# A change to a kernel

A Trainium2 kernel in Tile. Each change is traced through the code before it is run; then its result is given, and at the end why.

## The inputs

From the reference program:

~~~python
D_MODEL = 1024
BATCH = 1
SEQ = 1024
DEPTH = 1
DEC_BATCH = 8
DEC_SEQ = 8
PAST_LEN = 4096
PAGE_SIZE = 128
GDN_DK = 128
GDN_DV = 128
GDN_HEADS = D_MODEL // GDN_DV
GDN_KEY_DIM = GDN_HEADS * GDN_DK
GDN_VAL_DIM = GDN_HEADS * GDN_DV
CONV_WIDTH = 4
CONV_DIM = 2 * GDN_KEY_DIM + GDN_VAL_DIM
GDN_CHUNK = 64
SWA_HD = 64
SWA_HEADS = D_MODEL // SWA_HD
SWA_KV_HEADS = SWA_HEADS // 4
SWA_GROUP = SWA_HEADS // SWA_KV_HEADS
SWA_Q_DIM = SWA_HEADS * SWA_HD
SWA_KV_DIM = SWA_KV_HEADS * SWA_HD
WINDOW = 128
D_FF = 4 * D_MODEL
PLE_DIM = 256
EPS = 1e-6
IN_DIM = CONV_DIM + GDN_VAL_DIM + 2 * GDN_HEADS + SWA_Q_DIM + 2 * SWA_KV_DIM + 2 * D_MODEL
kernel_name = 'hybrid_gdn_swa_decoder_step'
_drawn_inputs = setup_inputs
def setup_inputs(seed: int = 0) -> dict:
    key = jax.random.key(seed)
    ks = jax.random.split(key, 32)
    f32 = jnp.float32
    nrm = lambda k, shape, s: jax.random.normal(k, shape, f32) * s
    dt = jnp.exp(jax.random.uniform(ks[10], (DEPTH, GDN_HEADS), f32, np.log(1e-3), np.log(1e-1)))
    return {
        'x_prompt': nrm(ks[0], (BATCH, SEQ, D_MODEL), 1.0),
        'x_sample': nrm(ks[1], (DEC_BATCH, DEC_SEQ, D_MODEL), 1.0),
        'cache_conv': nrm(ks[2], (DEPTH, DEC_BATCH, CONV_WIDTH - 1, CONV_DIM), 1.0),
        'state_gdn': nrm(ks[3], (DEPTH, DEC_BATCH, GDN_HEADS, GDN_DK, GDN_DV), 0.1),
        'cache_swa_k': nrm(ks[4], (DEPTH, DEC_BATCH, WINDOW, SWA_KV_HEADS, SWA_HD), 1.0),
        'cache_swa_v': nrm(ks[5], (DEPTH, DEC_BATCH, WINDOW, SWA_KV_HEADS, SWA_HD), 1.0),
        'p_prompt': nrm(ks[6], (DEPTH, BATCH, SEQ, PLE_DIM), 1.0),
        'p_sample': nrm(ks[7], (DEPTH, DEC_BATCH, DEC_SEQ, PLE_DIM), 1.0),
        'norm_mix': 1.0 + nrm(ks[8], (DEPTH, D_MODEL), 0.1),
        'w_in': nrm(ks[9], (DEPTH, D_MODEL, IN_DIM), D_MODEL ** -0.5),
        'conv_w': nrm(ks[11], (DEPTH, CONV_WIDTH, CONV_DIM), 0.5),
        'a_log': jnp.log(jax.random.uniform(ks[12], (DEPTH, GDN_HEADS), f32, 1.0, 16.0)),
        'dt_bias': dt + jnp.log(-jnp.expm1(-dt)),
        'gdn_norm': 1.0 + nrm(ks[13], (DEPTH, GDN_DV), 0.1),
        'q_norm': 1.0 + nrm(ks[14], (DEPTH, SWA_HD), 0.1),
        'k_norm': 1.0 + nrm(ks[15], (DEPTH, SWA_HD), 0.1),
        'attn_sinks': nrm(ks[16], (DEPTH, SWA_HEADS), 0.5),
        'w_out': nrm(ks[17], (DEPTH, D_MODEL, D_MODEL), D_MODEL ** -0.5),
        'norm_ffn': 1.0 + nrm(ks[18], (DEPTH, D_MODEL), 0.1),
        'w_up': nrm(ks[19], (DEPTH, D_MODEL, D_FF), D_MODEL ** -0.5),
        'w_down': nrm(ks[20], (DEPTH, D_FF, D_MODEL), D_FF ** -0.5),
        'norm_ple': 1.0 + nrm(ks[21], (DEPTH, D_MODEL), 0.1),
        'w_ple_gate': nrm(ks[22], (DEPTH, D_MODEL, D_MODEL), D_MODEL ** -0.5),
        'w_ple_proj': nrm(ks[23], (DEPTH, PLE_DIM, D_MODEL), PLE_DIM ** -0.5),
    }
def setup_inputs(seed=0):
    import zlib
    import numpy as np
    out = dict(_drawn_inputs(seed))
    spreads = {}
    factors = {'q_norm': 4.546, 'attn_sinks': 12.356, 'norm_ple': 4.475}
    for name, (base, spread) in spreads.items():
        noise = np.random.default_rng([zlib.crc32(name.encode()), seed]).standard_normal(out[name].shape)
        drawn = base * np.exp(spread * noise) if base else spread * noise
        out[name] = __import__('jax').numpy.asarray(drawn.astype(out[name].dtype))
    for name, factor in factors.items():
        out[name] = (out[name] * factor).astype(out[name].dtype)
    return out
~~~

## The kernel

This version passes the check below. Parts that the changes do not touch are left out, as marked.

~~~python
from contextlib import ExitStack
import numpy as np
import concourse.bass as bass
import concourse.tile as tile
from concourse import mybir
from concourse._compat import with_exitstack
F32 = mybir.dt.float32
F32R = mybir.dt.float32r
AF = mybir.ActivationFunctionType
ALU = mybir.AluOpType
AX = mybir.AxisListType
PSUM = bass.MemoryType.PSUM
DRAM = bass.MemoryType.DRAM
P = 128
NP = 1024
NS = 64
T = NP + NS
NB = 8
KT = 8
H = 8
CH = ((0, 384), (384, 384), (768, 320))
RAWW = 3 + NP + NB * 11
CONVW = RAWW - 3
EPS = 1e-6
NEG = -1e30
NUP = 32
MS = 72
# ... lines 28 to 32 left out
def hybrid_layer(ctx: ExitStack, tc: tile.TileContext, d):
    nc = tc.nc
    act = nc.scalar.activation
    tt = nc.vector.tensor_tensor
    ts = nc.vector.tensor_scalar
    stt = nc.vector.scalar_tensor_tensor
    mm = nc.tensor.matmul
    dma = nc.sync.dma_start
    cp = ctx.enter_context(tc.tile_pool(name="cp", bufs=1))
    wp = ctx.enter_context(tc.tile_pool(name="wp", bufs=2))
    xp = ctx.enter_context(tc.tile_pool(name="xp", bufs=8))
    sm = ctx.enter_context(tc.tile_pool(name="sm", bufs=2))
    dr = ctx.enter_context(tc.tile_pool(name="dr", bufs=1, space=DRAM))
    pg = ctx.enter_context(tc.tile_pool(name="pg", bufs=3, space=PSUM))
# ... lines 47 to 49 left out
    def pool(stack, name, bufs=1, **kw):
        return stack.enter_context(tc.tile_pool(name=name, bufs=bufs, reuse_waits="tile", **kw))
# ... lines 52 to 58 left out
    def const(name, shape):
        t = cp.tile(shape, F32, name=name, tag=name)
        late.append((t, d[name]))
        return t
    cst = const("cst", [P, 5, P])
    ident, tri, half, ones, maskq = (cst[:, i] for i in range(5))
# ... lines 65 to 71 stand in the diff
    self32 = const("sel32", [P, 4])
    vec = cp.tile([P, 32], F32, name="vec")
    late.append((vec, d["vec"].broadcast_to([P, 32])))
    alog, dtb, sinks = vec[:, 0:8], vec[:, 8:16], vec[:, 16:32]
    pwr = cp.tile([P, 64], F32, name="pwr")
    nc.vector.memset(pwr, -0.5)
    sel = cp.tile([P, 4], F32R, name="sel")
    gn05, qn8 = cp.tile([P, 1], F32, name="gn05"), cp.tile([P, 1], F32, name="qn8")
    nsink = cp.tile([P, 16], F32, name="nsink")
    def load_constants():
        for t, src in late:
            dma(t, src)
        act(sel, self32, AF.Copy)
        ts(out=gn05, in0=par[:, 24:25], scalar1=0.5, scalar2=None, op0=ALU.mult)
# ... lines 86 to 92 stand in the diff
        if b == NUP // 4 - 1:
            ple_order = len(order)
            order += [(d["wpp"][u], 1024) for u in range(2)]
        order += [(d["wdn"][b, u], 1024) for u in range(4)]
    order += [(d["wpg"][f], 1024) for f in range(KT)]
    wst = dict(raw=[], split=[], used=0, narrow=None)
    def w_load():
        if len(wst["raw"]) < len(order):
            src, n = order[len(wst["raw"])]
            raw = wp.tile([P, 1024], F32, name="wr", tag="wr", bufs=3)
            dma(raw[:, :n], src)
            wst["raw"].append((raw, n))
    def w_split():
        i = len(wst["split"])
        if i < len(order):
            raw, n = wst["raw"][i]
            if n == 128:
                hi, lo = wst["narrow"], None
                rv = raw[:, :n].rearrange("p (k m) -> p k m", m=16)
                both = hi.rearrange("p (k m) -> p k m", m=32)
                hv, lv = both[:, :, 0:16], both[:, :, 16:32]
            else:
                if 0 <= i - ple_order < 2:
                    hi, lo = (xp.tile([P, T], F32R, name=z, tag=t)[:, :1024] for z, t in (("wph", "xh"), ("wpl", "xl")))
                else:
                    hi = wp.tile([P, 1024], F32R, name="wh", tag="wh")
# ... lines 119 to 125 stand in the diff
        wst["used"] += 1
        while len(wst["raw"]) < min(i + 3, len(order)):
            w_load()
        while len(wst["split"]) < min(i + 2, len(order)):
            w_split()
        return wst["split"][i]
    def gemm(wcol, M, rhs, evac, inter=False):
        for _ in gemm_steps(wcol, M, rhs, evac, inter):
            pass
    side = []
    def flush():
        while side:
            side.pop(0)()
    def gemm_steps(wcol, M, rhs, evac, inter=False):
        n = len(rhs)
        def part(ps, k, c0, w):
            a, b = wcol(k)
            h, l = rhs[k]
            mm(ps[:M, :w], a, h[:, c0 : c0 + w], start=(k == 0), stop=False)
            mm(ps[:M, :w], a, l[:, c0 : c0 + w], start=False, stop=False)
            mm(ps[:M, :w], b, h[:, c0 : c0 + w], start=False, stop=(k == n - 1))
            if side:
                side.pop(0)()
        def bank():
            return pg.tile([P, 512], F32, name="ps", tag="ps")
# ... lines 151 to 158 left out
        for c0, w in CH:
# ... lines 160 to 164 left out
    def tile_steps(rhs, evac, M=P, inter=False):
        hi, lo = next_w()
        yield from gemm_steps(lambda k: (hi[:, k * M : k * M + M], lo[:, k * M : k * M + M]), M, rhs, evac, inter)
    def gemm_tile(rhs, evac, M=P, inter=False):
        for _ in tile_steps(rhs, evac, M, inter):
            pass
    def split_scaled(src, hi, lo, scale):
        act(hi, src, AF.Copy, scale=scale)
        stt(out=lo, in0=src, scalar=scale, in1=hi.bitcast(F32), op0=ALU.mult, op1=ALU.subtract)
    def col_rsqrt(sqs, selcols, M, mul, add, rb, np_):
        rows = rb[:M]
# ... lines 176 to 181 left out
        for c0, w in CH:
            sq = sqs(c0, w)
            hi = np_.tile([P, 384], F32R, name="nhi", tag="nhi", bufs=2)[:, :w]
            lo = np_.tile([P, 384], F32R, name="nlo", tag="nlo", bufs=2)[:, :w]
            act(hi, sq, AF.Copy)
            nc.gpsimd.tensor_tensor(lo, sq, hi.bitcast(F32), ALU.subtract)
            yield
            if prev:
                total(*prev)
            prev = (c0, w, hi, lo)
        yield
        total(*prev)
        n = 64 * M
        comp = sm.tile([P, 17], F32, name="comp", tag="comp")
        dma(comp[:n], rows)
        nc.gpsimd.tensor_scalar(out=comp[:n], in0=comp[:n], scalar1=mul, scalar2=add, op0=ALU.mult, op1=ALU.add)
        nc.gpsimd.tensor_tensor(comp[:n], comp[:n], pwr[:n, :17], ALU.pow)
        dd = dr.tile([M, T], F32, name="rsd", tag=f"rsd{M}", bufs=3)
        dma(dd.rearrange("m (p s) -> (m p) s", s=17), comp[:n])
# ... lines 201 to 210 stand in the diff
            mm(ps[:m, c : c + 1], acc[:, c * P : c * P + m], ones[:, 0:1], start=True, stop=True)
        for m, cs in ((P, slice(0, full)), (w - full * P, slice(full, n))):
            if m:
                ts(out=comp[:m, cs], in0=ps[:m, cs], scalar1=mul, scalar2=add, op0=ALU.mult, op1=ALU.add)
                nc.gpsimd.tensor_tensor(comp[:m, cs], comp[:m, cs], pwr[:m, cs], ALU.pow)
        ps = pst()
        for c in range(n):
            m = min(P, w - c * P)
# ... lines 219 to 226 stand in the diff
            rsqrt_pe(acc[:, c0 : c0 + w], c0, w, mul, add, rb, np_)
    def squares(src, np_):
        def f(c0, w):
            t = np_.tile([P, 384], F32, name="nsq", tag="nsq", bufs=2)[:, :w]
            act(t, src[:, c0 : c0 + w], AF.Square)
            return t
        return f
    xs = [(xp.tile([P, T], F32R, name="xh", tag="xh"), xp.tile([P, T], F32R, name="xl", tag="xl")) for _ in range(KT)]
    ectx = ctx.enter_context(ExitStack())
# ... lines 236 to 256 stand in the diff
        yield from tile_steps(xs, conv_raw(f, raw))
        return conv_rest(f, raw, cvp, dst)
    def conv_rest(f, raw, cvp, dst):
        rs = raw[:, 3 + NP :].rearrange("p (b t) -> p b t", t=11)
        nc.gpsimd.tensor_copy(cstate[:, f, 0:3], raw[:, NP : NP + 3])
        nc.gpsimd.tensor_copy(cstate[:, f, 3:27].rearrange("p (b t) -> p b t", t=3), rs[:, :, 8:11])
        c = cvp.tile([P, RAWW], F32, name="cacc", tag="cacc", bufs=2)
        cc = c[:, :CONVW]
        act(cc, raw[:, 0:CONVW], AF.Copy, scale=cw[:, f, 0:1])
        for j in range(1, 4):
            stt(out=cc, in0=raw[:, j : j + CONVW], scalar=cw[:, f, j : j + 1], in1=cc, op0=ALU.mult, op1=ALU.add)
        th = raw
        act(th[:, :CONVW], cc, AF.Tanh, scale=0.5)
        v = lambda z: z[:, NP + 3 : RAWW].rearrange("p (b t) -> p b t", t=11)[:, :, 0:8]
        if callable(dst):
            dst = dst()
        if dst is None:
            sg = cvp.tile([P, NS], F32, name="sg", tag="sg", bufs=2)
            stt(out=sg.rearrange("p (b t) -> p b t", t=8), in0=v(th), scalar=1.0, in1=v(c), op0=ALU.add, op1=ALU.mult)
            stt(out=c[:, :NP], in0=th[:, :NP], scalar=1.0, in1=c[:, :NP], op0=ALU.add, op1=ALU.mult)
            return c, sg
# ... lines 278 to 346 stand in the diff
        small(n, 64) for n in ("gc", "ngc", "egl", "ekd", "emid", "gex", "nre", "wsc", "egls"))
    gcs, ngcs, ekds, gexs, nres = (small(n, 8, NS) for n in ("gcs", "ngcs", "ekds", "gexs", "nres"))
    beta, betas = small("beta", 64), small("betas", 8, NS)
    xts = small("xts", H * NS + MS - NS)
# ... lines 351 to 353 left out
    qs = mp.tile([64, NB, 4, 4, 8], F32, name="qs")
# ... lines 355 to 357 left out
    rq, rqs = mp.tile([P, 8, 2, 8], F32, name="rq"), mp.tile([P, NB], F32, name="rqs")
    kctx = ctx.enter_context(ExitStack())
    sv = pool(kctx, "sv")
    k1 = kctx.enter_context(ExitStack())
    kp = pool(k1, "kp", 2)
    def tmp(name, n, parts=P):
# ... lines 364 to 380 stand in the diff
        e, s, s2, q = (lg4[:ntok, i, :n] for i in range(4))
        stt(out=e, in0=a, scalar=-1.0, in1=a, op0=ALU.mult, op1=ALU.min)
        act(e, e, AF.Exp)
        ts(out=s, in0=e, scalar1=2.0, scalar2=None, op0=ALU.add)
        nc.vector.reciprocal(s, s)
        tt(s, s, e, ALU.mult)
        tt(s2, s, s, ALU.mult)
        ts(out=q, in0=s2, scalar1=1.0 / 17, scalar2=None, op0=ALU.mult)
        for k in (15, 13, 11, 9, 7, 5, 3):
            stt(out=q, in0=q, scalar=1.0 / k, in1=s2, op0=ALU.add, op1=ALU.mult)
        stt(out=q, in0=q, scalar=1.0, in1=s, op0=ALU.add, op1=ALU.mult)
        ts(out=a, in0=a, scalar1=0.0, scalar2=None, op0=ALU.max)
        stt(out=a, in0=q, scalar=2.0, in1=a, op0=ALU.mult, op1=ALU.add)
        g = tmp("g" + sfx, n, ntok)
        stt(out=v3(g), in0=v3(a), scalar=-1.0, in1=bc(ea), op0=ALU.mult, op1=ALU.mult)
        return g
# ... lines 397 to 406 stand in the diff
    mm(pc[:, 128:192], half, g, start=True, stop=True)
    act(gc, pc[:, 0:64], AF.Copy)
    ts(out=ngc, in0=gc, scalar1=-1.0, scalar2=None, op0=ALU.mult)
    act(egl, pc[:, 64:128], AF.Exp)
    tt(ekd, pc[:, 64:128], gc, ALU.subtract)
    act(ekd, ekd, AF.Exp)
    act(gex, gc, AF.Exp)
    tt(emid[0:64], pc[0:64, 128:192], gc[0:64], ALU.subtract)
    stt(out=emid[64:128], in0=pc[64:128, 128:192], scalar=-1.0, in1=gc[64:128], op0=ALU.mult, op1=ALU.add)
# ... lines 416 to 418 left out
    tt(gbs.rearrange("p (h b) -> p h b", b=NB), gs[:, :, None].broadcast_to([NS, H, NB]),
       bsel[:, None, :].broadcast_to([NS, H, NB]), ALU.mult)
    mm(pc[:NS, 0:8], tris, gs, start=True, stop=True)
    mm(pc[:NS, 8:16], blks, gs, start=True, stop=True)
# ... lines 423 to 431 left out
    pt = pst()
# ... lines 433 to 455 left out
    def tok_major(src, samp, dst, scale, then=None):
# ... lines 457 to 464 left out
        pt = pst()
# ... lines 466 to 476 left out
    def key_rows(h, kT):
        dma(kTd[h], kT[:, :T])
        E = kp.tile([P, T], F32, name="E", tag="E")
# ... lines 480 to 502 left out
    def key_products(h, kT, E):
        kk = kp.tile([P, 8, P], F32, name="kk", tag="kk", bufs=1)
        for hf in range(2):
            ps = psc()
            for c in range(4):
                o = (hf * 4 + c) * P
                mm(ps[:, c * P : c * P + P], kT[:, o : o + P], kT[:, o : o + P], start=True, stop=True)
            tt(kk[:, hf * 4 : hf * 4 + 4].rearrange("p c f -> p (c f)"), ps, E[:, hf * 512 : hf * 512 + 512], ALU.mult)
            act(kk[64:128, hf * 4 : hf * 4 + 4, 0:64], ps[64:128].rearrange("p (c f) -> p c f", f=P)[:, :, 0:64], AF.Copy)
        for hf in range(2):
            r = slice(hf * 64, hf * 64 + 64)
            dma(kkL[hf, h].rearrange("c j i -> j c i"), kk[r, :, r])
        dma(kkB[h], kk[64:128, :, 0:64])
        if h % 4 == 3:
            for hf in range(2):
                o = hf * 64 + (h - 3) * 8
                dma(LT[o : o + 32], kkL[hf, h - 3 : h + 1].rearrange("h c j i -> (h c) j i"))
        ps = pst()
        mm(ps[:MS, :NS], kT[:, NP : NP + MS], kT[:, NP:T], start=True, stop=True)
        act(kks[:, h * NS : h * NS + NS], ps[:NS, :NS], AF.Copy)
    feat = []
    def feature_steps():
        t = ep.tile([P, T], F32, name="tg", tag="tg")
        feat.append(t)
        yield from tile_steps(xs, evac_to(t))
    def key_tile():
        kT = kp.tile([P, NP + MS], F32, name="kT", tag="kT")
        nc.gpsimd.memset(kT[:, T:], 0.0)
# ... lines 531 to 546 stand in the diff
        except StopIteration as e:
            kT = e.value
    k1.close()
    xd = dr.tile([64, 64, 64], F32, name="xd")
    xtd = dr.tile([P, 64, 64], F32, name="xtd")
    xsd = dr.tile([NS, 8, 8], F32, name="xsd")
    kksd = dr.tile([NS, H, 8], F32, name="kksd")
    def prep_sample(L, rk):
        gl, bl = gbsol[:, 0:8], gbsol[:, 8:16]
        ts(out=rk, in0=L.rearrange("p i j -> p (i j)")[:, 0:64:9], scalar1=4 * EPS, scalar2=None, op0=ALU.add)
        nc.gpsimd.tensor_tensor(rk, rk, pwr[:NS, 0:8], ALU.pow)
        yield
        br = sv.tile([P, 8], F32, name="br8", tag="br8")[:NS]
        stt(out=br, in0=rk, scalar=-1.0, in1=bl, op0=ALU.mult, op1=ALU.mult)
        dec, msk = (sv.tile([P, 64], F32, name=z, tag=z)[:NS].rearrange("p (i j) -> p i j", j=8) for z in ("dec8", "msk8"))
        dma(msk, d["msks"].broadcast_to([NS, 64]).rearrange("p (i j) -> p i j", j=8))
# ... lines 563 to 580 left out
        pt = pst()
# ... lines 582 to 586 left out
        stt(out=br, in0=rk, scalar=-1.0, in1=bsol, op0=ALU.mult, op1=ALU.mult)
        tt(beta, beta, rkt, ALU.mult)
        stt(out=nre, in0=rkt, scalar=-1.0, in1=gex, op0=ALU.mult, op1=ALU.mult)
# ... lines 590 to 604 left out
        for n, _ in enumerate(steps):
# ... lines 606 to 647 left out
        pt = pst()
        nc.tensor.transpose(pt[:NS, 0:8], rr, ident[:8, :8])
        stt(out=nres, in0=pt[:NS, 0:8], scalar=-1.0, in1=gexs, op0=ALU.mult, op1=ALU.mult)
        yield
    def advance(g, n=1):
        for _ in range(n):
# ... lines 654 to 659 left out
    qsd = dr.tile([8, P, NP], F32, name="qsd")
    k2 = kctx.enter_context(ExitStack())
    qp = pool(k2, "qp", 2)
    def head_norm(src, w):
        rb = qp.tile([P, T], F32, name="rb", tag="rb")
        yield from col_rsqrt(squares(src, qp), sel[:, 2:4], 2, 1.0 / 64, EPS, rb, qp)
        stt(out=src, in0=src, scalar=w, in1=rb, op0=ALU.mult, op1=ALU.mult)
# ... lines 667 to 674 left out
    def swa_v(i, vf):
        yield
# ... lines 677 to 682 left out
    def swa_q(j):
        t = qp.tile([P, T], F32, name="qf", tag="qf", bufs=3)
        sqs = []
        def evac(c0, w, ps):
            n = min(w, NP - c0)
            act(t[:, c0 : c0 + n], ps[:, :n], AF.Copy, scale=qn8)
            sq = qp.tile([P, 384], F32, name="qsq", tag="qsq", bufs=4)
            act(sq[:, :n], ps[:, :n], AF.Square)
# ... lines 691 to 698 stand in the diff
            for c0, n, sq in sqs:
                for c in range(n // P):
                    b = c0 // P + c
                    side.append(lambda b=b, s=sq[:, c * P : c * P + P]: mm(ln[:, b * 2 : b * 2 + 2], s, self32[:, 2:4],
# ... lines 703 to 716 stand in the diff
        act(sq, flat, AF.Square)
        ts(out=flat, in0=flat, scalar1=qn8[0:64], scalar2=None, op0=ALU.mult)
        yield
        ln = psc()
        for b in range(NB):
            mm(ln[:, b : b + 1], sq[:, b * P : b * P + P], ones[0:64, 0:1], start=True, stop=True)
        inverse_lengths(rqs, ln[:, :NB])
    running = []
    def step_all():
        for g in list(running):
            try:
                next(g)
# ... lines 729 to 731 left out
    for n in range(10):
        if n < 2:
            t = qp.tile([P, T], F32, name="qf", tag="qf", bufs=3)
            evac, then = evac_to(t), (swa_v if n else swa_k)(1, t)
        else:
            evac, then = swa_q(n - 2)
        for _ in tile_steps(xs, evac):
# ... lines 739 to 750 left out
    sl = pool(sctx, "sl")
    sp = pool(sctx, "sp", 2)
    obs = sl.tile([P, KT, NS], F32, name="obs")
    tgs = sp.tile([P, KT, NS], F32, name="tgs", bufs=1)
    dend = dr.tile([8, 2, NP], F32, name="dend")
    def swa_keys(kv):
        p_ = sl if kv % 2 else sp
        hi = p_.tile([P, NP], F32R, name="khi", tag="khi", bufs=1)
        lo = p_.tile([P, NP], F32R, name="klo", tag="klo", bufs=1)
        raw = lo.bitcast(F32)
        for o in (0, 64):
            dma(raw[o : o + 64], khd[kv])
        act(hi, raw, AF.Copy)
# ... lines 764 to 779 stand in the diff
            self.j = j
            self.qst = swa_queries(j)
            self.keys = pairs[j - 1].keys if j % 2 else swa_keys(j // 2)
            self.tab = sp.tile([P, 2, 2 * P], F32, name="tab", tag="tab")
            dma(self.tab, d["tab"][j])
    pairs, gates = [], []
    def scores(n):
        j, qb = divmod(n, 8)
        p = pairs[j]
        khi, klo = p.keys
        if qb == 0:
            p.nm = sp.tile([P, 2, 8], F32, name="nm", tag="nm")
            p.su = sp.tile([P, 2, 8], F32, name="su", tag="su")
        nk = 2 * P if qb else P
        k0 = (qb - 1) * P if qb else 0
        c0 = 2 * P - nk
# ... lines 796 to 800 left out
        pr = sp.tile([P, 2, 2 * P], F32, name="pr", tag="pr", bufs=3)
# ... lines 802 to 806 left out
        stt(out=nmq, in0=nmq, scalar=-1.0, in1=nsink[:, 2 * j : 2 * j + 2], op0=ALU.mult, op1=ALU.min)
        for e in range(2):
            act(pr[:, e, c0:], pr[:, e, c0:], AF.Exp, bias=p.nm[:, e, qb : qb + 1], accum_out=p.su[:, e, qb : qb + 1])
        p.pr = p.pr + [pr] if qb else [pr]
        if qb == 4 and j < 7:
            pairs.append(Pair(j + 1))
    def spread(n):
        j, qb = divmod(n, 8)
        p = pairs[j]
        pt = pst().rearrange("p (s e n) -> p s e n", s=2, e=2)
# ... lines 817 to 820 left out
        pT = sp.tile([P, 2, 2, P], F32, name="pTs", tag="pTs", bufs=4)
        act(pT[:, s0:], pt[:, s0:], AF.Copy)
        p.pT = p.pT + [pT] if qb else [pT]
# ... lines 824 to 829 left out
    def values(n):
# ... lines 831 to 835 left out
        c0 = (j // 2 % 2) * 64
# ... lines 837 to 841 left out
        tg = gates[j]
# ... lines 843 to 868 left out
    def swa_sample():
# ... lines 870 to 876 left out
        pr = sl.tile([P, 2 * P], F32, name="prs", bufs=1)
        nc.gpsimd.memset(pr[:, P + NS :], 0.0)
        for b in range(NB):
# ... lines 880 to 892 left out
            pk = pr[:, : P + NS]
# ... lines 894 to 906 left out
            pT = sl.tile([P, 2 * P], F32, name="pTsb", tag="pTsb", bufs=1)
# ... lines 908 to 910 left out
            for i in range(2):
                for c, v in enumerate((cv, vss)):
                    for e in range(2):
                        kv = 2 * i + e
                        mm(po[e * 64 : e * 64 + 64, i * 32 : i * 32 + 32], v[:, kv], pT[:, c * P + kv * 32 : c * P + kv * 32 + 32],
# ... lines 916 to 921 left out
            yield
    sample = swa_sample()
    vts = [(sl if i else sp).tile([P, 8, P], F32, name="vt2", tag="vt2", bufs=1) for i in range(2)]
    for i in range(2):
        dma(vts[i], vtd[i].rearrange("p (c f) -> p c f", f=P))
    pairs.append(Pair(0))
    steps = attend()
# ... lines 929 to 935 stand in the diff
            def step(n=n):
                if n >= 6:
                    next(steps, None)
                if n >= 45 and n % 6 == 1:
                    next(sample, None)
            side.append(step)
        gate_tile(j)
    flush()
    for _ in steps:
        pass
    advance(sample, 100)
    stt(out=obs, in0=tgs, scalar=1.0, in1=obs, op0=ALU.add, op1=ALU.mult)
    dma(obd[:, :, NP:T].rearrange("j p t -> p j t"), obs)
    for b in range(NB):
# ... lines 950 to 954 left out
    gp = pool(actx, "gp")
# ... lines 956 to 961 left out
    def gdn_head(h, prev):
        G = lambda name, shape, bufs=1, dt=F32: gp.tile(shape, dt, name=name, tag=name, bufs=bufs)
        hs = slice(h * 8, h * 8 + 8)
        kT = G("gkT", [P, NP + MS], 2)
# ... lines 966 to 986 left out
        qst = conv_steps(h, gp, q)
# ... lines 988 to 990 left out
        for _ in qst:
# ... lines 992 to 1001 left out
        ps = pst()
# ... lines 1003 to 1014 left out
        pt = psn()
        nc.tensor.transpose(pt[:NS, :P], q[:, NP:T], ident)
        act(pt[:NS, :P], pt[:NS, :P], AF.Square, accum_out=ssq[:NS, 8:9])
        for w, cs in ((P, slice(0, 8)), (NS, slice(8, 9))):
            nc.gpsimd.tensor_scalar(out=ssq[:w, cs], in0=ssq[:w, cs], scalar1=EPS * P, scalar2=4 * EPS * EPS * P,
                                    op0=ALU.mult, op1=ALU.add)
        sh = [64, 8, 64]
        nc.gpsimd.tensor_tensor(bl, bl, wsc[64:128, hs][:, :, None].broadcast_to(sh), ALU.mult)
# ... lines 1023 to 1025 left out
        wv = gp.tile([64, 8, 64], F32, name="wv", tag="wv")
        tt(wv, pw[:64].rearrange("p (c n) -> p c n", n=64), wsc[0:64, hs][:, :, None].broadcast_to(sh), ALU.mult)
        pw = pst()
        for c in range(8):
            mm(pw[:64, c * 64 : c * 64 + 64], x11[:, c], wv[:, c], start=True, stop=True)
        tt(xt[0:64, :, 64:128], pw[:64].rearrange("p (c n) -> p c n", n=64),
           beta[0:64, hs][:, :, None].broadcast_to(sh), ALU.mult)
        nc.gpsimd.tensor_tensor(kt, kt, ekd[:, hs][:, :, None].broadcast_to([P, 8, P]), ALU.mult)
# ... lines 1034 to 1045 stand in the diff
            nc.vector.tensor_copy(kq_data[:, :, a], z[:, NP:T].rearrange("p (g j t) -> p g j t", g=2, t=8))
        pq = psc()
        def key_states():
            for j in range(4):
                for g in range(2):
# ... lines 1051 to 1054 left out
        side.append(key_states)
        zst = tile_steps(xs, evac_z)
        for _ in range(2):
            next(zst)
# ... lines 1059 to 1070 left out
            r = gp.tile([P, P], F32, name="rs", tag="rs")
# ... lines 1072 to 1139 left out
        for _ in zst:
# ... lines 1141 to 1167 left out
    def split_mix(m, chunks):
        hi = xp.tile([P, T], F32R, name="mh", tag="xh")
        lo = xp.tile([P, T], F32R, name="ml", tag="xl")
        for c0, w in chunks:
# ... lines 1172 to 1176 left out
        m = gp.tile([P, RAWW if tag in ("raw", "cacc") else T], F32, name=tag, tag=tag, bufs=2)[:, :T]
# ... lines 1178 to 1184 left out
    def B(dt=F32, w=T):
        return tp.tile([P, w], dt, name="B", tag="B", bufs=2)
    hT = [bp.tile([P, T], F32, name=f"h{f}") for f in range(KT)]
    acc = bp.tile([P, T], F32, name="acc")
    def pair(f):
        if f < 5:
            return (bp.tile([P, T], F32R, name=f"ph{f}", tag=f"ph{f}"), bp.tile([P, T], F32R, name=f"pl{f}", tag=f"pl{f}"))
        return xp.tile([P, T], F32R, name="xh", tag="xh"), xp.tile([P, T], F32R, name="xl", tag="xl")
    def next_operand(f, w):
        hi, lo = pair(f)
        split_scaled(hT[f], hi, lo, w[:, f : f + 1])
        sq = B()
# ... lines 1197 to 1201 left out
    for f in range(KT):
        xr = B()
        dma(xr, d["xT"][f])
        def evac(c0, w, ps):
            hc, xc_ = hT[f][:, c0 : c0 + w], xr[:, c0 : c0 + w]
            if f:
                stt(out=hc, in0=ps[:, :w], scalar=0.5, in1=xc_, op0=ALU.mult, op1=ALU.add)
            else:
                act(hc, ps[:, :w], AF.Copy, scale=0.5)
                tt(hc, hc, xc_, ALU.add)
        gemm_tile(ms, evac, inter=(f == 0))
        hs_.append(next_operand(f, n_ffn))
    rb2 = bp.tile([P, T], F32, name="rb2")
    col_rsqrt_pe(acc, 1.0 / 1024, EPS, rb2, tp)
    for blk in range(NUP // 4):
        hid = []
        for j in range(4):
            hi = xp.tile([P, T], F32R, name="uh", tag="xh")
            lo = xp.tile([P, T], F32R, name="ul", tag="xl")
            def evac(c0, w, ps):
                t = tp.tile([P, 384], F32, name="ut", tag="ut")[:, :w]
                s = tp.tile([P, 384], F32, name="us", tag="us", bufs=2)[:, :w]
                stt(out=t, in0=ps[:, :w], scalar=0.0, in1=rb2[:, c0 : c0 + w], op0=ALU.max, op1=ALU.mult)
                act(s, t, AF.Square)
                act(hi[:, c0 : c0 + w], s, AF.Copy)
                tt(lo[:, c0 : c0 + w], s, hi[:, c0 : c0 + w].bitcast(F32), ALU.subtract)
            gemm_tile(hs_, evac, inter=(blk + j == 0))
            hid.append((hi, lo))
        last = blk == NUP // 4 - 1
# ... lines 1231 to 1246 stand in the diff
                    hc = hT[f][:, c0 : c0 + w]
                    tt(hc, hc, ps[:, :w], ALU.add)
                gemm(lambda k: (wh[:, k * 256 + j * P : k * 256 + j * P + P], wl[:, k * 256 + j * P : k * 256 + j * P + P]),
                     P, hid, evac)
                if last:
                    hs_.append(next_operand(f, n_ple))
    def ple(f):
        res = []
        for i, (c0, w) in enumerate(CH):
            ps = pst() if i == 2 else psc()
            for k, (h_, l_) in enumerate(prhs):
# ... lines 1258 to 1261 left out
            res.append(ps)
# ... lines 1263 to 1265 left out
    for f in range(KT):
        pr = dict(zip((c0 for c0, _ in CH), ple(f) if f else first))
        def evac(c0, w, ps):
            t = tp.tile([P, 384], F32, name="ut", tag="ut")[:, :w]
            tt(t, ps[:, :w], rb2[:, c0 : c0 + w], ALU.mult)
            act(t, t, AF.Tanh, scale=0.5)
            stt(out=t, in0=t, scalar=1.0, in1=pr[c0][:, :w], op0=ALU.add, op1=ALU.mult)
            hc = hT[f][:, c0 : c0 + w]
            stt(out=hc, in0=t, scalar=0.5, in1=hc, op0=ALU.mult, op1=ALU.add)
            dma(d["o_y"][f, :, c0 : c0 + w], hc)
        gemm_tile(hs_, evac, inter=(f == 0))
# ... lines 1277 to 1312 left out
def arrange(x_prompt, x_sample, cache_conv, state_gdn, cache_swa_k, cache_swa_v, p_prompt, p_sample, norm_mix, w_in,
            conv_w, a_log, dt_bias, gdn_norm, q_norm, k_norm, attn_sinks, w_out, norm_ffn, w_up, w_down, norm_ple,
            w_ple_gate, w_ple_proj):
    c = np.ascontiguousarray
    cols = lambda a, b: np.concatenate([a.reshape(NP, -1), b.reshape(NS, -1)], 0).T
    def wtiles(w, n):
        K, F = w.shape
        return c(w.reshape(K // P, P, F // n, n).transpose(2, 1, 0, 3)).reshape(F // n, P, (K // P) * n)
    w = w_in[0]
    wl = np.concatenate([w[:, :4096], w[:, 4112:]], 1)
    vecs = lambda v: v[0].reshape(-1, P).T
    dn = w_down[0].reshape(8, 4, P, 4, 256).transpose(0, 3, 2, 1, 4)
    par = np.concatenate([vecs(norm_mix), vecs(norm_ffn), vecs(norm_ple), gdn_norm[0][:, None],
                          np.tile(q_norm[0], 2)[:, None], np.tile(k_norm[0], 2)[:, None]], 1)
    a = dict(
        xT=c(cols(x_prompt, x_sample)).reshape(KT, P, T),
        pT=c(cols(p_prompt[0], p_sample[0])).reshape(2, P, T),
# ... lines 1330 to 1336 stand in the diff
        ck=c(cache_swa_k[0].transpose(0, 3, 2, 1)), cv=c(cache_swa_v[0]),
        ckn=c(cache_swa_k[0].reshape(NB, P, 256)), cvn=c(cache_swa_v[0].reshape(NB, P, 256)),
    )
    a.update(shape_constants())
    return a
OUTS = dict(
    o_y=(KT, P, T), o_conv=(P, 24, 27), o_gp=(H, P, P), o_gs=(H, P, NB, P), o_kp=(2, P, P), o_ks=(2, P, NS),
    o_vp=(P, 2, P), o_vs=(NS, 2, P), o_ksc=(NB, 120, 256), o_vsc=(NB, 120, 256),
)
def results(r):
    c = np.ascontiguousarray
    y = r["o_y"].reshape(1024, T).T
    cs = r["o_conv"].transpose(2, 1, 0).reshape(27, 3072)
    ks = r["o_ks"].reshape(256, NB, 8).transpose(1, 2, 0)
    vs = r["o_vs"].reshape(NB, 8, 256)
# ... lines 1352 to 1370 left out
~~~

## The check

Each version is built for the chip and then run in the instruction-level simulator with its race detector on. The run must end, and the outputs must be finite and agree with the reference within bounds. A version can fail by a data race, a semaphore race, a deadlock, NaN or inf, wrong values, a read of memory that it has not written, or a refusal by the build. The simulator fills memory that was never written with NaN and refuses most reads of bytes that still belong to an earlier tile. Tile gives a tile its slot at its first write; tiles of one tag take their slots in the order in which the code first writes them, while other ready work may be reordered; a deadlock over slots is found when the kernel is built.

## Change 1, to the kernel above

~~~diff
--- before.py
+++ after.py
@@ -65,7 +65,7 @@
     c64 = const("c64", [NS, 200])
     tris, blks, maskqs = (c64[:, i * 64 : i * 64 + 64] for i in range(3))
     bsel = c64[:, 192:200]
-    par = const("par", [P, 27])
+    par = cp.tile([P, 27], F32, name="par", tag="par")
     n_mix, n_ffn, n_ple = par[:, 0:8], par[:, 8:16], par[:, 16:24]
     kn = par[:, 26:27]
     cw = const("cw", [P, 24, 4])
@@ -86,7 +86,7 @@
         ts(out=qn8, in0=par[:, 25:26], scalar1=0.125, scalar2=None, op0=ALU.mult)
         ts(out=nsink, in0=sinks, scalar1=-1.0, scalar2=None, op0=ALU.mult)
     order = [(d["win"][f], 1024) for f in WIN_ORDER]
-    order.insert(2, (d["wba"], 128))
+    order.insert(0, (d["wba"], 128))
     order += [(d["wout"][f], 1024) for f in range(KT)]
     for b in range(NUP // 4):
         order += [(d["wup"][4 * b + j], 1024) for j in range(4)]
@@ -119,7 +119,7 @@
                     lo = wp.tile([P, 1024], F32R, name="wl", tag="wl")
                 rv, hv, lv = raw[:, :n], hi[:, :n], lo[:, :n]
             act(hv, rv, AF.Copy)
-            (nc.gpsimd if i > 1 else nc.vector).tensor_tensor(lv, rv, hv.bitcast(F32), ALU.subtract)
+            (nc.gpsimd if i > 2 else nc.vector).tensor_tensor(lv, rv, hv.bitcast(F32), ALU.subtract)
             wst["split"].append((hi, lo))
     def next_w():
         i = wst["used"]
@@ -201,10 +201,11 @@
         g = P // M
         for m in range(M):
             dma(rb[m * g : m * g + g], dd[m : m + 1, :].broadcast_to([g, T]))
-    def rsqrt_pe(acc, c0, w, mul, add, rb, np_):
+    def rsqrt_pe(acc, c0, w, mul, add, rb, np_, comp=None):
         n = (w + P - 1) // P
         ps = psn()
-        comp = sm.tile([P, 4], F32, name="rcomp", tag="rcomp")
+        if comp is None:
+            comp = sm.tile([P, 4], F32, name="rcomp", tag="rcomp")
         full = w // P
         for c in range(n):
             m = min(P, w - c * P)
@@ -219,8 +220,6 @@
             dg = np_.tile([P, P], F32, name="dg", tag="dg", bufs=2)
             ts(out=dg[:m, :m], in0=ident[:m, :m], scalar1=comp[:m, c : c + 1], scalar2=None, op0=ALU.mult)
             mm(ps[:, c * P : c * P + m], ones[:m], dg[:m, :m], start=True, stop=True)
-        if rb is None:
-            return ps
         act(rb[:, c0 : c0 + w], ps[:, :w], AF.Copy)
     def col_rsqrt_pe(acc, mul, add, rb, np_):
         for c0, w in CH:
@@ -236,21 +235,25 @@
     ep = pool(ectx, "ep", 2, side="right")
     actx = ctx.enter_context(ExitStack())
     lp = pool(actx, "lp")
-    cache = lp.tile([P, 24, NB, 3], F32, name="cache")
     cstate = lp.tile([P, 24, 27], F32, name="cstate")
+    rsb = lp.tile([P, T], F32, name="rsb")
+    rst, rst2 = lp.tile([P, 9], F32, name="rst"), lp.tile([P, 8], F32, name="rst2")
+    def scaled(dst, ps, c0, w):
+        tt(dst, ps, rsb[:, c0 : c0 + w], ALU.mult)
     def evac_to(dst):
         def f(c0, w, ps):
-            act(dst[:, c0 : c0 + w], ps[:, :w], AF.Copy)
+            scaled(dst[:, c0 : c0 + w], ps[:, :w], c0, w)
         return f
     def conv_raw(f, raw):
         rs = raw[:, 3 + NP :].rearrange("p (b t) -> p b t", t=11)
         nc.gpsimd.memset(raw[:, 0:3], 0.0)
-        nc.gpsimd.tensor_copy(rs[:, :, 0:3], cache[:, f])
+        nc.gpsimd.tensor_copy(rs[:, :, 0:3], cstate[:, f, 3:27].rearrange("p (b t) -> p b t", t=3))
         def evac(c0, w, ps):
             n = min(w, NP - c0)
-            act(raw[:, 3 + c0 : 3 + c0 + n], ps[:, :n], AF.Copy)
+            scaled(raw[:, 3 + c0 : 3 + c0 + n], ps[:, :n], c0, n)
             if n < w:
-                act(rs[:, :, 3:11], ps[:, n:w].rearrange("p (b t) -> p b t", t=8), AF.Copy)
+                v = lambda z: z.rearrange("p (b t) -> p b t", t=8)
+                tt(rs[:, :, 3:11], v(ps[:, n:w]), v(rsb[:, NP:T]), ALU.mult)
         return evac
     def conv_steps(f, cvp, dst):
         raw = cvp.tile([P, RAWW], F32, name="raw", tag="raw", bufs=2)
@@ -278,69 +281,60 @@
         stt(out=dst[:, :NP], in0=th[:, :NP], scalar=1.0, in1=c[:, :NP], op0=ALU.add, op1=ALU.mult)
         stt(out=dst[:, NP:T].rearrange("p (b t) -> p b t", t=8), in0=v(th), scalar=1.0, in1=v(c), op0=ALU.add, op1=ALU.mult)
         return dst
-    ba = ep.tile([P, T], F32, name="ba", tag="qraw", bufs=1)[:32]
-    raw0 = [ep.tile([P, RAWW], F32, name="raw0", tag="tg") for _ in range(2)]
+    raw0, ba = (ep.tile([P, RAWW], F32, name=z, tag="tg") for z in ("raw0", "ba"))
+    ba = ba[:32, :T]
     with ExitStack() as st:
         pp = pool(st, "pp", 2)
         wst["narrow"] = pp.tile([P, 256], F32R, name="wn", bufs=1)
         x_in = [pp.tile([P, KT, w], F32, name=f"xc{i}", bufs=1) for i, (_, w) in enumerate(CH)]
-        for i, (c0, w) in enumerate(CH):
-            for k in (0, 4):
-                dma(x_in[i][:, k : k + 4], d["xT"][k : k + 4, :, c0 : c0 + w].rearrange("k p t -> p k t"))
-            if i == 0:
-                load_constants()
+        halves = [(i, k) for i in range(3) for k in (0, 4)]
+        def x_load(i, k):
+            c0, w = CH[i]
+            dma(x_in[i][:, k : k + 4], d["xT"][k : k + 4, :, c0 : c0 + w].rearrange("k p t -> p k t"))
+        x_load(0, 0)
+        dma(par, d["par"])
+        w_load()
+        x_load(0, 4)
+        w_load()
+        load_constants()
+        for n, (i, k) in enumerate(halves[2:]):
+            x_load(i, k)
+            if n == 1:
                 w_load()
-            else:
-                w_load()
-        dma(cache, d["cachec"])
-        def x_norm(i):
+        dma(cstate, d["cachec"])
+        def x_parts(i):
             c0, w = CH[i]
             x = x_in[i]
+            for k in range(KT):
+                hi, lo = (z[:, c0 : c0 + w] for z in xs[k])
+                nk = n_mix[:, k : k + 1]
+                act(hi, x[:, k], AF.Copy, scale=nk)
+                stt(out=lo, in0=x[:, k], scalar=nk, in1=hi.bitcast(F32), op0=ALU.mult, op1=ALU.subtract)
+        def x_roots(i):
+            c0, w = CH[i]
             sq = pp.tile([P, KT, 384], F32, name="xsq", tag="xsq", bufs=2)[:, :, :w]
             for k in (0, 4):
-                act(sq[:, k : k + 4], x[:, k : k + 4], AF.Square)
+                act(sq[:, k : k + 4], x_in[i][:, k : k + 4], AF.Square)
             n = 4
             while n:
                 tt(sq[:, 0:n], sq[:, 0:n], sq[:, n : 2 * n], ALU.add)
                 n //= 2
-            rs = rsqrt_pe(sq[:, 0], c0, w, 1.0 / 1024, EPS, None, pp)
-            yield
+            rsqrt_pe(sq[:, 0], c0, w, 1.0 / 1024, EPS, rsb, pp, rst[:, c0 // P :])
+        def logits(i):
+            c0, w = CH[i]
+            ps = pg.tile([P, 512], F32, name="ps", tag="ps")
             for k in range(KT):
-                hi, lo = (z[:, c0 : c0 + w] for z in xs[k])
-                stt(out=x[:, k], in0=x[:, k], scalar=n_mix[:, k : k + 1], in1=rs[:, :w], op0=ALU.mult, op1=ALU.mult)
-                act(hi, x[:, k], AF.Copy)
-                (nc.vector if k % 4 == 0 else nc.gpsimd).tensor_tensor(lo, x[:, k], hi.bitcast(F32), ALU.subtract)
-            yield
-        n0, n1, n2 = (x_norm(i) for i in range(3))
-        next(n0)
-        w_split()
-        evacs = [conv_raw(8 + h, raw0[h]) for h in range(2)]
-        keys, (wb, _) = [next_w() for _ in range(2)], next_w()
-        next(n0)
-        def turn(i):
-            c0, w = CH[i]
-            c = slice(c0, c0 + w)
-            pk = [pg.tile([P, 512], F32, name="ps", tag="ps") for _ in range(2)]
-            pb = pg.tile([P, 512], F32, name="ps", tag="ps")
-            for k in range(KT):
-                x_h, x_l = (z[:, c] for z in xs[k])
-                for ps, (hi, lo) in zip(pk, keys):
-                    a, b = (z[:, k * P : k * P + P] for z in (hi, lo))
-                    mm(ps[:, :w], a, x_h, start=(k == 0), stop=False)
-                    mm(ps[:, :w], a, x_l, start=False, stop=False)
-                    mm(ps[:, :w], b, x_h, start=False, stop=(k == KT - 1))
-                for j, z in enumerate((x_h, x_l)):
-                    mm(pb[:32, :w], wb[:, k * 32 : k * 32 + 32], z, start=(k + j == 0), stop=(k + j == KT))
-            act(ba[:, c], pb[:32, :w], AF.Copy)
-            for f, ps in zip(evacs, pk):
-                f(c0, w, ps)
-        turn(0)
-        next(n1)
-        next(n1)
-        turn(1)
-        next(n2)
-        next(n2)
-        turn(2)
+                for j, z in enumerate(xs[k]):
+                    mm(ps[:32, :w], wb[:, k * 32 : k * 32 + 32], z[:, c0 : c0 + w], start=(k + j == 0), stop=(k + j == KT))
+            act(ba[:, c0 : c0 + w], ps[:32, :w], AF.Copy)
+        wb, _ = next_w()
+        st8 = tile_steps(xs, conv_raw(8, raw0))
+        for i in range(3):
+            x_parts(i)
+            logits(i)
+            x_roots(i)
+            next(st8)
+        nc.gpsimd.tensor_tensor(rst2, rst[:, 0:8], rst[:, 0:8], ALU.mult)
     def small(name, n, parts=P, **kw):
         return lp.tile([parts, n], F32, name=name, tag=name, **kw)
     gc, ngc, egl, ekd, emid, gex, nre, wsc, egls = (
@@ -364,17 +358,19 @@
         return sv.tile([parts, n], F32, name=name, tag=name)
     ea = tmp("ea", 8)
     act(ea, alog, AF.Exp)
-    def gates_tm(pt, nch, ntok, beta, sfx):
+    def gates_tm(pt, nch, ntok, rt, beta, sfx):
         n = H * nch
         lg = sm.tile([P, 2, 64], F32, name="lg", tag="lg")
         b, a = lg[:ntok, 0, :n], lg[:ntok, 1, :n]
         v3 = lambda z: z.rearrange("p (h c) -> p h c", c=nch)
         bc = lambda z: z[:ntok, :, None].broadcast_to([ntok, H, nch])
         part = lambda o: pt[:, :, o : o + 8].rearrange("p c h -> p h c")
-        nc.vector.tensor_copy(v3(b), part(0))
-        tt(v3(b), part(16), v3(b), ALU.add)
-        tt(v3(a), part(8), bc(dtb), ALU.add)
-        tt(v3(a), part(24), v3(a), ALU.add)
+        rt = rt[:, None, :].broadcast_to([ntok, H, nch])
+        for z, o in ((b, 0), (a, 8)):
+            nc.vector.tensor_copy(v3(z), part(o))
+            tt(v3(z), part(o + 16), v3(z), ALU.add)
+            tt(v3(z), v3(z), rt, ALU.mult)
+        tt(v3(a), v3(a), bc(dtb), ALU.add)
         act(beta, b, AF.Tanh, scale=0.5)
         ts(out=beta, in0=beta, scalar1=1.0, scalar2=0.5, op0=ALU.add, op1=ALU.mult)
         lg4 = sm.tile([P, 4, 64], F32, name="lg4", tag="lg4")
@@ -397,10 +393,10 @@
     pt = pst()
     for c in range(8):
         nc.tensor.transpose(pt[:, c * 32 : c * 32 + 32], ba[:, c * P : c * P + P], ident[:32, :32])
-    g = gates_tm(pt[:, :256].rearrange("p (c f) -> p c f", f=32), 8, P, beta, "")
+    g = gates_tm(pt[:, :256].rearrange("p (c f) -> p c f", f=32), 8, P, rst[:, 0:8], beta, "")
     pt = pst()
     nc.tensor.transpose(pt[:NS, :32], ba[:, NP:T], ident[:32, :32])
-    gs = gates_tm(pt[:NS, :32].rearrange("p (c f) -> p c f", f=32), 1, NS, betas, "s")
+    gs = gates_tm(pt[:NS, :32].rearrange("p (c f) -> p c f", f=32), 1, NS, rst[:NS, 8:9], betas, "s")
     pc = pst()
     mm(pc[:, 0:64], tri, g, start=True, stop=True)
     mm(pc[:, 64:128], ones, g, start=True, stop=True)
@@ -531,16 +527,17 @@
         return kT
     todo = []
     for h in range(H + 2):
-        if h > 1:
+        if h:
             st = conv_steps(8 + h, kp, key_tile) if h < H else feature_steps()
             next(st)
             next(st)
-            key_products(*todo.pop(0))
+            if h > 1:
+                key_products(*todo.pop(0))
             next(st)
         if 0 < h <= H:
             todo.append((h - 1, kT, key_rows(h - 1, kT)))
-        if h < 2:
-            kT = conv_rest(8 + h, raw0[h], kp, key_tile)
+        if h == 0:
+            kT = conv_rest(8, raw0, kp, key_tile)
             continue
         try:
             next(st)
@@ -691,8 +688,8 @@
             sqs.append((c0, n, sq))
             if n < w:
                 for e in range(2):
-                    act(qs[:, :, j // 2, (2 * j) % 4 + e], ps[e * 64 : e * 64 + 64, n:w].rearrange("p (b t) -> p b t", t=8),
-                        AF.Copy)
+                    v = lambda z: z[e * 64 : e * 64 + 64].rearrange("p (b t) -> p b t", t=8)
+                    tt(qs[:, :, j // 2, (2 * j) % 4 + e], v(ps[:, n:w]), v(rsb[:, NP:T]), ALU.mult)
         def then():
             ln = psc()
             dma(qsd[j], t[:, :NP])
@@ -703,14 +700,19 @@
                                                                            start=True, stop=True))
             yield
             flush()
-            inverse_lengths(rq[:, j], ln[:, :16].rearrange("p (b e) -> p e b", e=2))
+            rows = lambda z: z[:, None, 0:8].broadcast_to([P, 2, 8])
+            inverse_lengths(rq[:, j], ln[:, :16].rearrange("p (b e) -> p e b", e=2), rows(rst2), rows(rst))
         return evac, then()
-    def inverse_lengths(dst, sums):
+    def inverse_lengths(dst, sums, r2=None, r1=None):
         n = int(np.prod(dst.shape[1:]))
         act(dst, sums, AF.Copy, scale=1.0 / 64)
         d2 = dst if len(dst.shape) == 2 else dst.rearrange("p e b -> p (e b)")
+        if r1 is not None:
+            nc.gpsimd.tensor_tensor(dst, dst, r2, ALU.mult)
         nc.gpsimd.tensor_scalar(out=d2, in0=d2, scalar1=EPS, scalar2=None, op0=ALU.add)
         nc.gpsimd.tensor_tensor(d2, d2, pwr[:, :n], ALU.pow)
+        if r1 is not None:
+            nc.gpsimd.tensor_tensor(dst, dst, r1, ALU.mult)
     def swa_qs():
         flat = qs.rearrange("p b k g t -> p (b k g t)")
         sq = qp.tile([64, NB * P], F32, name="qf", tag="qf", bufs=3)
@@ -764,16 +766,15 @@
         tt(lo, raw, hi.bitcast(F32), ALU.subtract)
         return hi, lo
     def swa_queries(j):
-        qst = []
-        qf = ep.tile([P, NP], F32, name="qraw", tag="qraw", bufs=1)
-        dma(qf, qsd[j])
-        for e in range(2):
-            s = slice(e * 64, e * 64 + 64)
-            o = slice(64 - e * 64, 128 - e * 64)
-            q = (sl if j % 2 else sp).tile([P, NP], F32R, name="qst", tag="qst", bufs=2)
-            act(q[s], qf[s], AF.Copy)
-            (nc.gpsimd if j or e else nc.vector).tensor_tensor(q[o], qf[s], q[s].bitcast(F32), ALU.subtract)
-            qst.append(q)
+        qst = [(sl if j % 2 else sp).tile([P, NP], F32R, name="qst", tag="qst", bufs=2) for _ in range(2)]
+        for c in (slice(0, 512), slice(512, NP)):
+            qf = ep.tile([P, 512], F32, name="qraw", tag="qraw", bufs=1)
+            dma(qf, qsd[j, :, c])
+            for e, q in enumerate(qst):
+                s = slice(e * 64, e * 64 + 64)
+                o = slice(64 - e * 64, 128 - e * 64)
+                act(q[s, c], qf[s], AF.Copy)
+                (nc.gpsimd if j or e else nc.vector).tensor_tensor(q[o, c], qf[s], q[s, c].bitcast(F32), ALU.subtract)
         return qst
     class Pair:
         def __init__(self, j):
@@ -929,7 +930,11 @@
     def gate_tile(j):
         tg = ep.tile([P, T], F32, name="tg", tag="tg")
         gates.append(tg)
-        gemm_tile(xs, lambda c0, w, ps: act(tg[:, c0 : c0 + w], ps[:, :w], AF.Tanh, scale=0.5))
+        def evac(c0, w, ps):
+            t = tg[:, c0 : c0 + w]
+            scaled(t, ps[:, :w], c0, w)
+            act(t, t, AF.Tanh, scale=0.5)
+        gemm_tile(xs, evac)
         nc.gpsimd.tensor_copy(tgs[:, j], tg[:, NP:T])
     for j in range(8):
         for n in range(24 * j, 24 * j + 24):
@@ -1034,12 +1039,15 @@
         ts(out=kts, in0=kts, scalar1=ekds[:, h : h + 1], scalar2=None, op0=ALU.mult)
         gt = G("gt", [P, T], 2)
         def evac_z(c0, w, ps):
-            th = gp.tile([P, 384], F32, name="th", tag="th", bufs=2)[:, :w]
-            act(th, ps[:, :w], AF.Tanh, scale=0.5)
-            stt(out=gt[:, c0 : c0 + w], in0=th, scalar=1.0, in1=ps[:, :w], op0=ALU.add, op1=ALU.mult)
+            th = gp.tile([P, 384], F32, name="th", tag="th")[:, :w]
+            z = gt[:, c0 : c0 + w]
+            scaled(z, ps[:, :w], c0, w)
+            act(th, z, AF.Tanh, scale=0.5)
+            stt(out=z, in0=th, scalar=1.0, in1=z, op0=ALU.add, op1=ALU.mult)
         def evac_ga(c0, w, ps):
-            th = gp.tile([P, 384], F32, name="th", tag="th", bufs=2)[:, :w]
-            act(th, ps[:, :w], AF.Tanh, scale=0.5)
+            th = gp.tile([P, 384], F32, name="th", tag="th")[:, :w]
+            scaled(th, ps[:, :w], c0, w)
+            act(th, th, AF.Tanh, scale=0.5)
             g_ = gt[:, c0 : c0 + w]
             stt(out=g_, in0=th, scalar=1.0, in1=g_, op0=ALU.add, op1=ALU.mult)
         for a, z in enumerate((kT, q)):
@@ -1231,16 +1239,17 @@
         if last:
             hs_ = []
             wpl, prhs = [next_w() for _ in range(2)], []
-            for k in range(2):
-                pr = B()
-                dma(pr, d["pT"][k])
-                hi = xp.tile([P, T], F32R, name="pph", tag="xh")
-                lo = xp.tile([P, T], F32R, name="ppl", tag="xl")
-                act(hi, pr, AF.Copy)
-                tt(lo, pr, hi.bitcast(F32), ALU.subtract)
-                prhs.append((hi, lo))
         for u in range(4):
             wh, wl = next_w()
+            if last and u == 2:
+                for k in range(2):
+                    pr = B()
+                    dma(pr, d["pT"][k])
+                    hi = xp.tile([P, T], F32R, name="pph", tag="xh")
+                    lo = xp.tile([P, T], F32R, name="ppl", tag="xl")
+                    act(hi, pr, AF.Copy)
+                    tt(lo, pr, hi.bitcast(F32), ALU.subtract)
+                    prhs.append((hi, lo))
             for j in range(2):
                 f = 2 * u + j
                 def evac(c0, w, ps):
@@ -1330,7 +1339,7 @@
         win=wtiles(wl, P), wba=wtiles(w[:, 4096:4112], 16)[0], wout=wtiles(w_out[0], P), wup=wtiles(w_up[0], P),
         wdn=c(dn).reshape(8, 4, P, 1024), wpg=wtiles(w_ple_gate[0], P), wpp=wtiles(w_ple_proj[0], 512),
         par=c(par), cw=c(conv_w[0].reshape(4, 24, P).transpose(2, 1, 0)),
-        cachec=c(cache_conv[0].reshape(NB, 3, 24, P).transpose(3, 2, 0, 1)),
+        cachec=c(np.pad(cache_conv[0].reshape(NB * 3, 24, P).transpose(2, 1, 0), ((0, 0), (0, 0), (3, 0)))),
         vec=c(np.concatenate([a_log[0], dt_bias[0], attn_sinks[0]])[None]),
         sinkc=c(np.repeat(attn_sinks[0], 8)[:, None]),
         s0=c(state_gdn[0].transpose(1, 2, 0, 3)),
~~~

### Trace

1. Inventory, in diff order.
 - `par` leaves `late` and becomes a plain tile in `cp`.
 - `wba` moves to weight index 0. Splits 0 to 2 go to the vector engine.
 - `rsqrt_pe` gains `comp`, and the `rb is None` return goes.
 - `cache` goes; `rsb`, `rst`, `rst2` enter `lp`; `cstate` receives `cachec`. The evacuations in `evac_to` and `conv_raw` multiply by `rsb`.
 - `raw0` and `ba` share tag `tg`. The start becomes `x_parts`, `logits`, `x_roots`, `next(st8)`.
 - `gates_tm` gets `rt`. The key loop starts its own convolution at h=1.
 - `swa_q` samples take `rsb`; `inverse_lengths` takes `r2`, `r1`.
 - `swa_queries` loads halves of 512.
 - `gate_tile`, `evac_z`, `evac_ga` scale first; `th` drops to one buffer.
 - `prhs` moves to u == 2. `cachec` is padded.

2. `par`. `dma(par, d["par"])` is traced before `load_constants()`, which reads `par[:, 24:25]`, and before `x_parts`, which reads `n_mix`. `cst`, used by `rsqrt_pe`, stays in `late`. Each reader has an earlier writer.

3. Weight order. Three `w_load` calls fill the three `wr` slots with wba, key 0, key 1. `next_w` (i=0) needs 3 raws, already present, and makes splits 0 and 1: split 0 has n=128, taking `wst["narrow"]`, set just above, as 8x32 columns; split 1 takes `wh`/`wl`. At `st8`'s first `next`, i=1: for its slot raw 3 waits for raw 0's readers, the copy and subtract of split 0, and split 2 takes the second `wh`. `ple_order` is computed after the insertion and the total length is unchanged, so its indices stand. Could `narrow` outlive `pp`? Only `logits` reads it, inside the `with`.

4. `rsqrt_pe` with `rst[:, c0 // P :]`. Offsets are 0, 3, 6. For c0=0, n=3 and full=3, so columns 0 to 2 are written; the zero-row tail is skipped by `if m`. For c0=768, w=320: full=2, columns 6 and 7 on 128 rows, then column 8 on 64 rows. Is the unwritten half of column 8 read? `rst2` reads `rst[:, 0:8]`; the gates read `rst[:NS, 8:9]`, NS=64. The question closes there.

5. Start loop, i=0, 1, 2. `x_parts(i)` writes columns c0..c0+w of all eight `xs` pairs. `logits(i)` reads those same columns, 16 matmuls with start at k+j=0 and stop at k+j=8 (k=7, j=1). `x_roots(i)` squares the untouched `x_in[i]`, then `act(rb[:, c0 : c0 + w], ...)` writes `rsb`. `next(st8)` multiplies chunk i and evacuates through `rsb`. Does the third `next` finish the third evacuation? `st8` is never exhausted. Lines 160-164 are left out; the key loop's three `next` calls followed by a caught `StopIteration` fix three yields. Its last evacuation sits on an unprinted line, presumably before the yield in a five-line body of bank, loop, part, evacuation, yield; nothing printed contradicts it.

6. `cstate`. The array is [P,24,24] padded by 3 in front of its last axis, so [P,24,27], with (b,t) in 3:27. `conv_raw(f)` copies row f before `conv_rest(f)` overwrites it; each f is convolved once. Columns 0:3 are written by `conv_rest` before output. The cache read is sound.

7. Tag `tg`, two slots: `raw0` is first written by the memset in `conv_raw`, `ba` by `logits(0)`. The third tile, from `feature_steps`, comes at h=8. `raw0` ends with `conv_rest(8)`, `ba` with the two gate transposes, both earlier in the program. No wait circles back. RAWW=1115 covers T=1088.

8. Key loop. h=0: `conv_rest(8, raw0, ...)`, continue. h=1: three steps of tile 9, append head 0, then `kT` from `StopIteration`. h=2: `key_products` of head 0, append head 1. h=8: products of head 6, append head 7, first feature. h=9: products of head 7. Eight heads in, eight out.

9. Scaling algebra. `xs` now holds x·n_mix without the root. Conv, features, gate, z and ga are linear before their nonlinearity and each multiplies by `rsb` per token column first. `gates_tm` adds hi and lo parts, multiplies by `rt` (token row, chunk c), then adds `dtb`: the bias is not scaled. For q, the prompt stores unscaled t; the factor becomes r·(r²·ms+EPS)^-0.5, with `dst` [P,2,8] and `rows` [P,2,8] matching, chunk innermost. The sample q is scaled at evacuation, so `rqs` takes no r. How `rq` enters the scores is left out; its per-query meaning stands. Is any GEMM on `xs` missed? Printed ones are all covered.

10. Operand rules. The sample tt reads PSUM at rows 64.. and `rsb` at the same rows: one PSUM input, one SBUF input. The Trainium skill's VectorE page ties its hang to two SBUF tensor inputs in different quadrants, which does not occur here. `rst2` and the new products on gpsimd have only SBUF operands, and the PSUM copy `act(dst, sums, ...)` stays on ScalarE.

11. `swa_queries`. Half 0 writes q0 then q1; half 1 of `qf` (one slot) waits for half 0's four readers. Those wait for `qst` slots held by Pair j-2, whose score reads come earlier in program order. `q[s]` and `q[o]` cover all 128 rows in both halves. The chain ends.

12. `th` with one slot: each evacuation writes it, reads it and releases it at its stt before the next is traced. `gt` is scaled, then rewritten in place after `act` reads it, so silu is unchanged. `evac_ga` works in place.

13. `prhs` at u == 2. Slots of `xh`: hid 4, wph 2, pph 2 make 8. f=5 then waits for hid, whose last readers are the f=6 and f=7 matmuls. Do those wait for f=5's operand? They read `wh` and `hid` and evacuate into `hT[6]`, `hT[7]`; no. `B` alternates two slots: pr0 follows the squares of f=2, f=3, which depend only on finished GEMMs. `first` uses `prhs` afterwards. No cycle.

14. Space. `lp` gains 4352+36+32 and loses 2304; `ep` loses 2304 (4352 to 2048), nearly balancing while both live. `gp` loses 1536 for `th`; if `ep` is closed there, the net is about +0.6 KiB. The total cannot be formed from the printed lines, so a small risk remains.

15. Weighing. No printed access lacks an earlier writer and no slot wait closes a ring. The riskiest new access is the evacuation through `rsb[:, c0 : c0 + w]`, closed by `x_roots(i)` before `next(st8)`. What remains is the unformed space total in the `gp` stage and the unseen yield order. The forecast is that the version passes.

Verdict before the run: it passes the check (chance of passing: 80 in 100).

### Result

The version passed the check.

## Why change 1 passed

A near version read memory that it had not written, or went out of bounds:

~~~text
RuntimeError: Attempt to read data for sbuf tensor rsb_116 (id: 34) accessed memory that's uninitialized
~~~

From that version to this one:

~~~diff
--- before.py
+++ after.py
@@ -333,8 +333,6 @@
             x_parts(i)
             logits(i)
-            if i:
-                x_roots(i - 1)
+            x_roots(i)
             next(st8)
-        x_roots(2)
         nc.gpsimd.tensor_tensor(rst2, rst[:, 0:8], rst[:, 0:8], ALU.mult)
     def small(name, n, parts=P, **kw):
~~~

`xs` now holds x·n_mix without the root, and the evacuations of `st8` multiply by `rsb`. The place most easily broken is the first trip of the start loop: `next(st8)` runs a GEMM chunk whose evacuation is `scaled(raw[:, 3 + c0 : 3 + c0 + n], ps[:, :n], c0, n)`, which reads `rsb[:, c0 : c0 + w]`. What keeps it right is `x_roots(i)` traced just before it; its `rsqrt_pe` call ends in `act(rb[:, c0 : c0 + w], ps[:, :w], AF.Copy)` with `rb` = `rsb`.

The near version ran `x_roots(i - 1)` under `if i:` and `x_roots(2)` after the loop. At i=0 nothing had written columns 0 to 383 when `next(st8)` evacuated chunk 0; the other two chunks were likewise a trip late. The message names `rsb_116` as uninitialized. It gives no columns; chunk 0 is likely the first read.

The message also bears on the unprinted yield position: had the evacuation of chunk i waited for a later `next`, each root would have been traced before it.

The deciding rule comes from the code and the message: Tile takes dependencies from the order in which accesses are traced, so a read traced before the write gets no wait on it. That the chip computes correctly is not run.

The trace in hindsight. Step 5 decided it, and step 15 named the same access and line. It rested on a guess, "presumably before the yield in a five-line body"; the near run supports it.

Two small statements are false and change nothing. Step 3: "Only `logits` reads it": the subtract in `w_split` also reads the hi half of `narrow`, through `hv.bitcast(F32)`; that split too runs inside the `with`, at `wb, _ = next_w()`. Step 7: "the two gate transposes": there are nine on `ba`, eight in the loop over c and one for the samples.

Step 9 left the use of `rq` to unprinted lines, and step 14 could not total the space. The pass settles both for the build and the simulator.

To carry over. When a normalising factor is moved from a GEMM's input to its evacuation, check chunk by chunk that the factor's write is traced before the generator step that evacuates that chunk, starting with the first trip.
